# Transformer layer: mixed sparse attention, product-key experts and gated embedding tail

A Trainium2 kernel in raw Bass, and a series of changes to it. Each change is traced through the code, then its result is given.

The kernel runs one layer over four tiles of 128 tokens: a first norm, four attention branches, a gated merge added into `xs`, a second norm, product-key expert selection, and a tail with an embedding gate and a final norm. PE does the matmuls and transposes, ScalarE the activations and many PSUM copies, and VectorE the reductions, the top-k and the weighted row sums. GPSIMD gathers expert rows into eight slots, two of which are at first `xs` tiles saved to `xdram` beforehand, and SP streams weight blocks through rings. The first two tiles use gathered expert rows, while the last two run through dense score chunks and value chunks on PE. Each engine has its own instruction stream, and hand-placed semaphore counts order every exchange between them.

## The inputs

The reference program's inputs, by name, type and shape:

~~~text
x: float32 [1, 512, 1024]
p: float32 [1, 1, 512, 256]
g_mix: float32 [1, 1024]
w_in: float32 [1, 1024, 4120]
a_sink: float32 [1, 2, 4]
rel_bias: float32 [32, 16]
cmp_pos: float32 [1, 32, 64]
cmp_k_w1: float32 [1, 2048, 256]
cmp_k_w2: float32 [1, 256, 64]
cmp_v_w1: float32 [1, 2048, 256]
cmp_v_w2: float32 [1, 256, 64]
w_up_a: float32 [1, 512, 1024]
w_up_b: float32 [1, 512, 1024]
w_o: float32 [1, 1024, 1024]
g_ffn: float32 [1, 1024]
peer_wq: float32 [1, 1024, 2048]
peer_k1: float32 [1, 128, 128]
peer_k2: float32 [1, 128, 128]
peer_u: float32 [1, 16384, 1024]
peer_v: float32 [1, 16384, 1024]
g_ple: float32 [1, 1024]
w_ple_gate: float32 [1, 1024, 1024]
w_ple: float32 [1, 256, 1024]
g_final: float32 [1024]
~~~

## The kernel

This version passes the check below. Parts that the changes do not touch are left out, as marked.

~~~python
import math
from contextlib import ExitStack
import numpy as np
import concourse.bass as bass
from concourse import mybir
D = 1024
S = 512
P = 128
TILES = S // P
KC = D // P
HALF = 512
DH = 64
HEADS = 8
GROUPS = 2
REP = HEADS // GROUPS
BUCKETS, MAX_EXACT, MAX_DIST = 32, 16, 128
CMP_LEN, CMP_STRIDE, CMP_HID = 32, 16, 256
NCMP = S // CMP_STRIDE - CMP_LEN // CMP_STRIDE + 1
LPAIR = CMP_LEN // 2
PK = 128
PH = 8
TK = 16
COLS = PH * TK
PLE = 256
EPS = 1e-6
NEG = -1e30
SCALE = DH ** -0.5
RUNS = [(0, 1, 16), (1, 1, 8), (2, 1, 5), (3, 1, 4), (4, 1, 3), (5, 3, 2), (8, 8, 1)]
NCAND = sum(na * nb for _, na, nb in RUNS)
LOW_RUNS = [(0, 1, 0, 8), (1, 1, 0, 4), (2, 2, 0, 2), (4, 4, 0, 1)]
HIGH_RUNS = [(0, 1, 8, 16), (1, 1, 4, 8), (2, 1, 2, 5), (3, 1, 2, 4), (4, 1, 1, 3), (5, 3, 1, 2), (8, 8, 0, 1)]
NLOW = sum(na * (b1 - b0) for _, na, b0, b1 in LOW_RUNS)
ROW_LEN = [nb for _, na, nb in RUNS for _ in range(na)]
ROW_START = [sum(ROW_LEN[:r]) for r in range(TK)]
PICK_ORDER = [h * TK + k for h0, h1, k0 in ((0, 4, 0), (4, 8, 0), (0, 8, 8)) for h in range(h0, h1)
              for k in range(k0, k0 + 8)]
ZT = 13
NAT_COLS = 3 * 128 + 24
NATB = 4
B_NAT = ZT
B_W1 = B_NAT + NATB
B_MG = B_W1 + 8
# ... lines 43 to 48 left out
NBLK = B_WQ1 + 2 * PH
NPACK = B_UP1 + 2 * PH
RING = 5
SLOTS = 8
NG = 2
DT = (TILES - NG) * P
CHUNKS = PK
SRING = 4
WGRP = 4
WG = DT // WGRP
FIRST_MIX = 62
TURN_AT = 59
EARLY_DOTS = 126
STEP_ROWS = (2, 3)
LATE = 4
HT = 2 * P
def bucket_onehot():
    width = S + P
    out = np.zeros((BUCKETS + 1, width), np.float32)
    for y in range(width):
        dist = y - (P - 1)
        if dist < 0:
            out[BUCKETS, y] = 1.0
# ... lines 72 to 78 left out
def build(nc, a, out):
    f32, i32, u32 = mybir.dt.float32, mybir.dt.int32, mybir.dt.uint32
    ALU, ACT, AX = mybir.AluOpType, mybir.ActivationFunctionType, mybir.AxisListType
    V, T, A, G = nc.vector, nc.tensor, nc.scalar, nc.gpsimd
    ctx = ExitStack()
    with ctx:
        def sb(name, shape, dt=f32):
            return ctx.enter_context(nc.sbuf_tensor(name, shape, dt))
        def sem(name):
            return ctx.enter_context(nc.semaphore(name))
# ... lines 89 to 105 left out
        ARENA = 50176
        ar = sb("arena", [P, ARENA])
        def place(start, shape, dt=None):
            n = int(np.prod(shape))
            assert start + n <= ARENA, (start, shape)
            v = ar[:, start:start + n]
            if dt is not None:
                v = v.bitcast(dt)
            if len(shape) == 2:
                v = v.rearrange("p (a b) -> p a b", a=shape[0])
            if len(shape) == 3:
                v = v.rearrange("p (a b c) -> p a b c", a=shape[0], b=shape[1])
            return v, start + n
        XS, ODD, SRG = 40960, 45056, 46080
        H2 = 32768
        SL = H2 + 2 * D
        xs, _ = place(XS, [TILES, D])
        ring, _ = place(ODD, [RING, D])
        odd, _ = place(ODD, [D])
        stream, end = place(SRG, [SRING, D])
        assert end == ARENA
        early, _ = place(SL, [TILES, D])
        slots = [place(SL + i * D, [D])[0] for i in range(SLOTS - 2)] + [xs[:, t, :] for t in range(NG, TILES)]
        assert SL + (SLOTS - 2) * D <= XS
        mix_rows = sum(STEP_ROWS[s % 2] for s in range(WG + 1))
        early_sums = EARLY_DOTS + mix_rows - NG * COLS
        low_slots = NG * COLS + -(-early_sums // SLOTS) * SLOTS
        vslots = slots[:SLOTS - 2] + [place(H2 + i * D, [D])[0] for i in range(2)]
        def row_slot(n):
            return (slots if n < low_slots else vslots)[n % SLOTS]
        at = 0
        hT, at = place(at, [KC, S])
        oT, at = place(at, [2, REP, S])
        qk, at = place(at, [11, S])
# ... lines 140 to 215 left out
        psum = ctx.enter_context(nc.psum_tensor("psum", [P, 8, HALF], f32))
        ps = [psum[:, i, :] for i in range(8)]
        dot_rows = [psum[:, 2 * t:2 * t + 2, :].rearrange("p a b -> p (a b)") for t in range(NG)]
        def chunk_scores(c):
            return ps[6 + c % 2][:, 0:DT]
        def mix_bank(g):
            return ps[4 + g % 2]
# ... lines 223 to 226 left out
        rdram = nc.dram_tensor("bias_rows", (2 * HEADS, S + P), f32, kind="Internal").ap()
        xdram = nc.dram_tensor("late_rows", (TILES, P, D), f32, kind="Internal").ap()
# ... lines 229 to 315 left out
        PAIR = REP // 2
        BATCH = [(n, rh, br) for n in range(TILES) for rh in range(PAIR) for br in range(4)]
        SWA, SLC, WIN, CMP = range(4)
# ... lines 319 to 324 left out
        PAIRS = [0]
# ... lines 326 to 357 left out
            if b < B_WO1:
                return B_UP1 + b - B_WQ0
            if b < B_WQ1:
                return B_WO0 + b - B_WO1
            return B_UP1 + b - B_WQ1
        VALUE_BANK = (6, 4)
        def hidden(kv, hb):
            return ps[((1, 2), (7, 5))[kv][hb]][:, 0:GROUPS * NCMP]
        TAIL_W = 20
        FIRST_TAIL = 76
        ORDER = (0, 2, 3, 1)
        TURN_BANK = (2, 6, 2, 6)
        EMBED = (0, 4, 0, 4)
        block = ctx.enter_context(nc.Block())
        @block.sync
        def _(sp):
            for t in range(TILES):
                sp.dma_start(xs[:, t, :], a["x"][t * P:(t + 1) * P, :]).then_inc(x_loaded[t], 16)
            sp.dma_start(small[:, :], a["small"]).then_inc(consts_loaded, 16)
            sp.dma_start(relb[0:BUCKETS, :], a["rel_bias"]).then_inc(rel_loaded, 16)
            sp.dma_start(hot[:, :], a["hot"]).then_inc(rel_loaded, 16)
            for b in range(NBLK):
# ... lines 380 to 394 left out
                if b == B_WQ1 + RING - 1:
                    sp.wait_ge(wo_added, 2 * TILES)
                    for t in range(TILES):
                        sp.dma_start(xdram[t, :, :], xs[:, t, :]).then_inc(rows_stashed, 16)
            for i in range(2 * CHUNKS):
                if i < SRING:
                    sp.wait_ge(*used_up(NBLK - 1 - (NBLK - 2 - i) % RING))
                else:
                    sp.wait_ge(*stream_used(i - SRING))
                src = a["ut"][i, :, :] if i < CHUNKS else a["vd"][i - CHUNKS, :, :]
                sp.dma_start(stream[:, i % SRING, :], src).then_inc(stream_loaded[i % SRING], 16)
                if i == CHUNKS + SRING - 1:
                    sp.wait_ge(mix_made, WG)
                    for t in range(NG):
                        sp.dma_start(xs[:, t, :], xdram[t, :, :]).then_inc(rows_back, 16)
                piece, off = divmod(i - CHUNKS - TAIL_W, 4)
                if off == 0 and 0 <= piece < KC:
                    sp.wait_ge(values_made, 4 * piece + 4)
                    sp.dma_start(wpg[:, piece, :], a["w_pg"][:, piece, :]).then_inc(consts_loaded, 16)
                if off == 0 and KC <= piece < KC + 2:
                    sp.wait_ge(values_made, 4 * piece + 4)
                    sp.dma_start(wple[:, piece - KC, :], a["w_ple"][:, piece - KC, :]).then_inc(consts_loaded, 16)
                if i == CHUNKS + TAIL_W + 40:
                    sp.wait_ge(values_made, 44)
                    sp.dma_start(pT, a["pT"]).then_inc(consts_loaded, 16)
                if i == CHUNKS + TAIL_W + 44:
                    sp.wait_ge(values_made, 48)
                    sp.dma_start(gfin, a["g_final"]).then_inc(consts_loaded, 16)
            sp.wait_ge(row_used, low_slots)
            for t in range(NG, TILES):
                sp.dma_start(xs[:, t, :], xdram[t, :, :]).then_inc(rows_back, 16)
            for o, t in enumerate(ORDER):
                sp.wait_ge(tile_done, o + 1)
                sp.dma_start(out[t * P:(t + 1) * P, :], xs[:, t, :]).then_inc(out_stored, 16)
            sp.wait_ge(out_stored, 16 * TILES)
        @block.gpsimd
        def _(pool):
            G.memset(epsc[:, :], EPS).then_inc(pool_consts_set, 1)
            G.iota(iota[:, :], pattern=[[1, P]], base=0, channel_multiplier=0,
                   allow_small_or_imprecise_dtypes=True).then_inc(pool_consts_set, 1)
# ... lines 435 to 448 left out
            def gather(n):
# ... lines 450 to 458 left out
                if n == SLOTS - 2:
                    pool.wait_ge(rows_stashed, 16 * TILES)
                    pool.wait_ge(rows_normed, 2 * TILES)
                if n >= SLOTS:
                    pool.wait_ge(row_used, n - SLOTS + 1)
                if low_slots <= n < low_slots + SLOTS and n % SLOTS >= SLOTS - 2:
                    pool.wait_ge(dense_scores, CHUNKS)
                G.indirect_dma_start(out=row_slot(n), out_offset=None, in_=a["v"] if values else a["u"],
                                     in_offset=bass.IndirectOffsetOnAxis(ap=eidx[:, col:col + 1], axis=0)
# ... lines 468 to 471 left out
        def _(act):
            nac = [0]
            def after(ins):
                nac[0] += 1
                ins.then_inc(act_step, 1)
                act.wait_ge(act_step, nac[0])
            act.wait_ge(pool_consts_set, 1)
            def norm_rows(t, col, sq):
                after(A.activation(sq[t], xs[:, t, :], ACT.Square, accum_out=stat[:, col + t:col + t + 1]))
# ... lines 481 to 508 left out
            for kv in range(2):
                act.wait_ge(cmp_hidden_ready, kv + 1)
                for hb in range(2):
                    last = A.activation(gT[:, kv, hb, :], hidden(kv, hb), ACT.Gelu_apprx_tanh)
                last.then_inc(cmp_gelu_ready, 1)
            def pt_evac(i):
                n, rh, br = BATCH[i]
                rowsn = NCMP if br == CMP else P
                for q in range(PAIRS[i], PAIRS[i + 1]):
                    if q % 2 == 0:
                        act.wait_ge(probs_turned, q + 1)
                        if q >= 4:
                            act.wait_ge(values_added, q - 3)
                        A.activation(pts[0:rowsn, q % 4, :], ps[5 + q % 2][0:rowsn, :], ACT.Copy).then_inc(turned_out_act, 1)
            for i in range(len(BATCH) + 2):
                if i >= 2:
                    pt_evac(i - 2)
                if i < len(BATCH):
# ... lines 527 to 535 left out
                    if i % 2:
                        m, j = divmod(i // 2, 2)
                        act.wait_ge(gate_made, i // 2 + 1)
                        A.activation(gz[:, :, m, j * HT:(j + 1) * HT], ps[4].rearrange("p (h n) -> p h n", h=2),
                                     ACT.Copy).then_inc(gate_out, 1)
            act.wait_ge(gate_out, 2 * KC)
            for h in range(2):
                for m in range(0, KC, 2):
                    A.activation(gz[:, h, m:m + 2, :], gz[:, h, m:m + 2, :], ACT.Sigmoid).then_inc(gate_sig, 1)
            def peer_norm(t0, t1):
                for t in range(t0, t1):
                    act.wait_ge(wo_added, 2 * t + 2)
                    norm_rows(t, 8, hn)
                A.activation(stat[:, 12 + t0:12 + t1], stat[:, 8 + t0:8 + t1], ACT.Sqrt, scale=1.0 / D,
                             bias=epsc[:, :]).then_inc(rms_ready, 1)
            def turned_evac(h2T, h):
                for b in range(4):
                    act.wait_ge(rows_turned, KC + 4 * h + b + 1)
                    A.activation(h2T[:, 2 * b:2 * b + 2, :], ps[4 * h + b].rearrange("p (a b) -> p a b", a=2),
                                 ACT.Copy).then_inc(hT_ready, 1)
            def query_evac(h, p):
                act.wait_ge(query_ready, PH * h + p + 1)
                A.activation(qT[:, 2 * p:2 * p + 2, :], ps[4 + p % 2].rearrange("p (a b) -> p a b", a=2),
                             ACT.Copy).then_inc(query_out, 1)
            def score_evac(h, p):
                act.wait_ge(keyscores_ready, PH * h + p + 1)
                for t in range(2):
                    A.activation(s12[2 * h + t][:, 2 * p:2 * p + 2, :],
                                 ps[6 + p % 2][:, t * 2 * PK:(t + 1) * 2 * PK].rearrange("p (a b) -> p a b", a=2),
                                 ACT.Copy).then_inc(keyscores_out, 1)
            def heads_evac(h):
                for p in range(PH):
                    query_evac(h, p)
                    if p:
                        score_evac(h, p - 1)
                score_evac(h, PH - 1)
            def gate_exp(t):
                act.wait_ge(gate_args_ready, t + 1)
                A.activation(gdif[:, t, :], gdif[:, t, :], ACT.Exp).then_inc(gate_exps_ready, 1)
            def tail_norm(o):
                t = ORDER[o]
                act.wait_ge(sum_out, o + 1)
                A.activation(tjunk, xs[:, t, :], ACT.Square, accum_out=stat[:, 16 + t:17 + t]).then_inc(tail_rms, 1)
                act.wait_ge(tail_rms, 2 * o + 1)
                A.activation(stat[:, 32 + t:33 + t], stat[:, 16 + t:17 + t], ACT.Sqrt, scale=1.0 / D, bias=epsc[:, :]).then_inc(tail_rms, 1)
            def tail_gate(o):
                t = ORDER[o]
                act.wait_ge(tail_rrms, o + 1)
                for c in range(2):
                    act.wait_ge(tail_gate_made, 2 * o + c + 1)
                    A.activation(tsig[:, o % 2, c * HALF:(c + 1) * HALF], ps[TURN_BANK[o] + c], ACT.Sigmoid,
                                 scale=stat[:, 36 + t:37 + t]).then_inc(tail_gate_ready, 1)
            def tail_last_norm(o):
                t = ORDER[o]
                act.wait_ge(tail_added, o + 1)
                A.activation(tjunk, xs[:, t, :], ACT.Square, accum_out=stat[:, 20 + t:21 + t]).then_inc(final_rms, 1)
                act.wait_ge(final_rms, 2 * o + 1)
                A.activation(stat[:, 40 + t:41 + t], stat[:, 20 + t:21 + t], ACT.Sqrt, scale=1.0 / D, bias=epsc[:, :]).then_inc(final_rms, 1)
            peer_norm(0, 2)
            turned_evac(h2T0, 0)
            heads_evac(0)
            peer_norm(2, 4)
            turned_evac(h2T1, 1)
            heads_evac(1)
            gate_exp(0)
            gate_exp(1)
            def gelu_dots(t):
                act.wait_ge(row_used, COLS * (t + 1))
                A.activation(dots[:, t, :], dots[:, t, :], ACT.Gelu_apprx_tanh).then_inc(gelu_ready, 1)
            def dense_activate(c):
                late = WGRP * groups_before(c)
                sc = chunk_scores(c)
# ... lines 608 to 615 left out
            def copy_mix(g):
                c0 = first_copied(g)
                act.wait_ge(mix_made, g + 1)
                A.activation(mixed[:, c0:CHUNKS, WGRP * g:WGRP * (g + 1)],
                             mix_bank(g).rearrange("p (j c) -> p c j", j=WGRP)[:, c0:CHUNKS, :],
                             ACT.Copy).then_inc(mix_copied, 1)
            def part_hots(g):
                if g >= 2:
# ... lines 624 to 629 left out
            def gate_hots(g):
                act.wait_ge(hot2_apart, g + 1)
                for j in range(WGRP):
                    tok = WGRP * g + j
                    last = A.activation(hot2[:, g % 2, j, :], hot2[:, g % 2, j, :], ACT.Relu,
                                        scale=pickT[:, 3, tok:tok + 1], bias=pickT[:, 2, tok:tok + 1])
                last.then_inc(hot2_gated, 1)
            for c in range(CHUNKS):
                if c == 8:
                    act.wait_ge(experts_known, 3)
                if c == TURN_AT:
                    act.wait_ge(picks_turned, 2)
                    A.activation(pickT[:, 0:2, :], ps[4].rearrange("p (a b) -> p a b", a=2), ACT.Copy).then_inc(picks_out, 1)
                    A.activation(pickT[:, 2, :], ps[5][:, 0:DT], ACT.Copy).then_inc(picks_out, 1)
                    A.activation(pickT[:, 3, :], ps[5][:, 0:DT], ACT.Copy, scale=-1.0).then_inc(picks_out, 1)
                    act.wait_ge(picks_out, 3)
                g = c - FIRST_MIX
                if 1 <= g <= WG:
                    copy_mix(g - 1)
                if 0 <= g + 1 < WG:
                    if g == -1:
                        act.wait_ge(rows_stashed, 16 * TILES)
                    part_hots(g + 1)
                dense_activate(c)
                if 0 <= g + 1 < WG:
                    gate_hots(g + 1)
                if c == 40:
                    gate_exp(2)
                if c == 48:
                    gate_exp(3)
                if c == FIRST_MIX + 8:
                    gelu_dots(0)
            gelu_dots(1)
            act.wait_ge(values_made, 72)
            tail_norm(0)
            tail_gate(0)
            tail_last_norm(0)
            tail_norm(1)
            tail_norm(2)
            tail_gate(1)
            tail_norm(3)
            tail_last_norm(1)
            tail_gate(2)
            tail_last_norm(2)
            tail_gate(3)
            tail_last_norm(3)
        @block.vector
        def _(dve):
            ndv = [0]
            def after(ins):
                ndv[0] += 1
                ins.then_inc(dve_step, 1)
                dve.wait_ge(dve_step, ndv[0])
            V.memset(relb[BUCKETS:BUCKETS + 1, :], NEG).then_inc(mask_row_set, 1)
            def first_square(t):
                dve.wait_ge(x_loaded[t], 16)
                V.tensor_tensor_reduce(out=early[:, t, :], in0=xs[:, t, :], in1=xs[:, t, :], scale=1.0, scalar=0.0,
                                       op0=ALU.mult, op1=ALU.add, accum_out=stat[:, t:t + 1]).then_inc(squares_ready, 1)
            def first_norm(t):
                dve.wait_ge(rms_ready, t + 1)
                after(V.reciprocal(stat[:, 24 + t:25 + t], stat[:, 4 + t:5 + t]))
                V.tensor_scalar(early[:, t, :], xs[:, t, :], stat[:, 24 + t:25 + t], None, ALU.mult).then_inc(rows_normed, 1)
            first_square(1)
            first_norm(0)
# ... lines 694 to 728 left out
            def scores(i):
                n, rh, br = BATCH[i]
                if i >= 3:
                    dve.wait_ge(probs_turned, PAIRS[i - 2])
                if br == CMP:
                    dve.wait_ge(scores_ready, 4 * i + 4)
                    src = psum[:, 0:2, 0:2 * NCMP].rearrange("p g (r c) -> p g r c", r=2)
                    mask = cmask[:, n, :].unsqueeze(1).unsqueeze(1).broadcast_to([P, 2, 2, NCMP])
                    dst = sw[:, i % 3, :, 0:NCMP].rearrange("p (g r) c -> p g r c", g=2)
                    V.tensor_tensor(dst, src, mask, ALU.add).then_inc(scores_biased, 4)
                    dve.wait_ge(scores_biased, 4 * i + 4)
                    after(V.tensor_reduce(mx[:, i, :], sw[:, i % 3, :, 0:NCMP], AX.X, ALU.max))
                    V.tensor_scalar(nm[:, i, :], mx[:, i, :], NEG / 10, -1.0, ALU.max, ALU.mult).then_inc(max_ready, 1)
                    return
                w = P * len(key_tiles(n, br))
                for j in range(4):
                    rr, g = divmod(j, 2)
                    u = 2 * g + rr
                    h = g * REP + 2 * rh + rr
                    bias = (biasA if br == SWA else biasB)[:, h, w - 1::-1]
                    dve.wait_ge(scores_ready, 4 * i + j + 1)
                    V.tensor_tensor_reduce(out=sw[:, i % 3, u, 0:w], in0=ps[j][:, 0:w], in1=bias,
                                           scale=1.0, scalar=sink[:, h:h + 1] if br == SWA else NEG,
                                           op0=ALU.add, op1=ALU.max, accum_out=mx[:, i, u:u + 1]).then_inc(scores_biased, 1)
                dve.wait_ge(scores_biased, 4 * i + 4)
                ins = V.tensor_scalar(nm[:, i, :], mx[:, i, :], -1.0, None, ALU.mult)
                if br == SWA:
                    after(ins)
                    ins = V.tensor_tensor(by_group(esk[:, i, :]), heads_of(sink, rh), by_group(nm[:, i, :]), ALU.add)
                ins.then_inc(max_ready, 1)
# ... lines 759 to 780 left out
            def heads_evac(i):
                n, rh, br = BATCH[i]
                if br == CMP:
                    dve.wait_ge(values_added, PAIRS[i + 1])
                    V.tensor_copy(oT[:, :, 2 * rh:2 * rh + 2, n * P:(n + 1) * P],
                                  ps[7].rearrange("p (a r t) -> p a r t", a=2, r=2)).then_inc(heads_out, 1)
# ... lines 787 to 806 left out
                after(V.tensor_tensor(gz[:, h, m, :], gz[:, h, m, :], ps[4 + m % 4], ALU.mult))
                V.tensor_tensor(mT[:, m, h * HT:(h + 1) * HT], gz[:, h, m, 0:HT], gz[:, h, m, HT:2 * HT],
                                ALU.add).then_inc(merged, 1)
            def add_mixer(t):
                for c in range(2):
                    dve.wait_ge(wo_ready, 2 * t + c + 1)
                    V.tensor_tensor(xs[:, t, c * HALF:(c + 1) * HALF], xs[:, t, c * HALF:(c + 1) * HALF],
                                    ps[2 * (t % 2) + c][:, :], ALU.add).then_inc(wo_added, 1)
            def peer_norm(t0, t1):
                dve.wait_ge(rms_ready, TILES + 1 + (t0 > 0))
                after(V.reciprocal(stat[:, 28 + t0:28 + t1], stat[:, 12 + t0:12 + t1]))
                for t in range(t0, t1):
                    V.scalar_tensor_tensor(hn[t], xs[:, t, :], stat[:, 28 + t:29 + t], gffn,
                                           ALU.mult, ALU.mult).then_inc(rows_normed, 1)
            for m in range(KC):
                merge(0, m)
            add_mixer(0)
            add_mixer(1)
            merge(1, 0)
            dve.wait_ge(consts_loaded, 32)
            peer_norm(0, 2)
            for m in range(1, KC):
# ... lines 829 to 888 left out
            def number_low(t, half):
                number_experts(t, 4 * half, 4 * half + 4, 0, NLOW)
            def number_high(t, pair):
                number_experts(t, 2 * pair, 2 * pair + 2, 8, NCAND)
            def publish(t, h0, h1, k0, k1):
                V.tensor_copy(eidx[:, t * COLS:(t + 1) * COLS].rearrange("p (h k) -> p h k", h=PH)[:, h0:h1, k0:k1],
                              esel[:, h0:h1, k0:k1]).then_inc(experts_known, 1)
# ... lines 896 to 902 left out
            def gates(t):
                gd = gdif[:, t, :].rearrange("p (h k) -> p h k", h=PH)
                to = gate[:, t * COLS:(t + 1) * COLS] if t < NG else gateD[:, t - NG, :]
                dve.wait_ge(gate_exps_ready, t + 1)
                after(V.tensor_reduce(gsum, gd, AX.X, ALU.add))
                after(V.reciprocal(grec, gsum))
                last = V.tensor_tensor(to.rearrange("p (h k) -> p h k", h=PH), gd,
                                       grec.unsqueeze(2).broadcast_to([P, PH, TK]), ALU.mult)
                if t < NG:
                    after(last)
                else:
                    last.then_inc(dense_gates_ready, 1)
            def tail_scale(o):
                t = ORDER[o]
                dve.wait_ge(tail_rms, 2 * o + 2)
                V.reciprocal(stat[:, 36 + t:37 + t], stat[:, 32 + t:33 + t]).then_inc(tail_rrms, 1)
            def tail_turned(o):
                for c in range(2):
                    dve.wait_ge(tail_turned_pe, 2 * o + c + 1)
                    V.tensor_tensor(tT[:, o % 2, 4 * c:4 * c + 4, :], ps[TURN_BANK[o] + c].rearrange("p (a b) -> p a b", a=4),
                                    gple[:, 4 * c:4 * c + 4].unsqueeze(2).broadcast_to([P, 4, P]), ALU.mult).then_inc(tail_lhs_ready, 1)
            def tail_add(o):
                t = ORDER[o]
                dve.wait_ge(tail_embed_made, o + 1)
                for c in range(2):
                    dve.wait_ge(tail_gate_ready, 2 * o + c + 1)
                    last = V.tensor_tensor(tsig[:, o % 2, c * HALF:(c + 1) * HALF], tsig[:, o % 2, c * HALF:(c + 1) * HALF],
                                           ps[EMBED[o] + c], ALU.mult)
                after(last)
                V.tensor_tensor(xs[:, t, :], xs[:, t, :], tsig[:, o % 2, :], ALU.add).then_inc(tail_added, 1)
            def tail_out(o):
                t = ORDER[o]
                dve.wait_ge(final_rms, 2 * o + 2)
                after(V.reciprocal(stat[:, 44 + t:45 + t], stat[:, 40 + t:41 + t]))
                V.scalar_tensor_tensor(xs[:, t, :], xs[:, t, :], stat[:, 44 + t:45 + t], gfin,
                                       ALU.mult, ALU.mult).then_inc(tile_done, 1)
            def add_dense(t):
                if t == NG:
                    dve.wait_ge(rows_back, 16 * TILES)
                    dve.wait_ge(first_tile_made, 1)
                else:
                    dve.wait_ge(values_made, CHUNKS)
                for c in range(2):
                    b = VALUE_BANK[t - NG] + c
                    last = V.tensor_tensor(xs[:, t, c * HALF:(c + 1) * HALF], xs[:, t, c * HALF:(c + 1) * HALF], ps[b],
                                           ALU.add)
                last.then_inc(sum_out, 1)
            for p in range(PH):
                top_of_halves(0, p)
            pair_up(0)
            top_pairs(0)
            number_low(0, 0)
            publish(0, 0, 4, 0, 8)
            add_mixer(2)
            add_mixer(3)
            number_low(0, 1)
            number_high(0, 0)
            peer_norm(2, 4)
            for pair in range(1, 4):
                number_high(0, pair)
            publish(0, 4, 8, 0, 8)
            publish(0, 0, 8, 8, 16)
            def dot(t, k):
                n = t * COLS + k
                col = PICK_ORDER[k]
                dve.wait_ge(row_gathered[n % SLOTS], 16 * (n // SLOTS + 1))
                V.tensor_tensor_reduce(out=row_slot(n), in0=dot_rows[t], in1=row_slot(n),
                                       scale=1.0, scalar=0.0, op0=ALU.mult, op1=ALU.add,
                                       accum_out=dots[:, t, col:col + 1]).then_inc(row_used, 1)
            def weigh(t):
                dve.wait_ge(gelu_ready, t + 1)
# ... lines 974 to 977 left out
            def sum_early(k):
                n = NG * COLS + k
                w = wts[:, 0, PICK_ORDER[k]:PICK_ORDER[k] + 1]
                dve.wait_ge(row_gathered[n % SLOTS], 16 * (n // SLOTS + 1))
                dve.wait_ge(row_used, n)
                if k == 0:
                    V.tensor_scalar(early_sum, row_slot(n), w, None, ALU.mult).then_inc(row_used, 1)
                    return
                V.scalar_tensor_tensor(early_sum, row_slot(n), w, early_sum, ALU.mult, ALU.add).then_inc(row_used, 1)
            def accumulate(t, k):
                n = (NG + t) * COLS + k
# ... lines 989 to 992 left out
                if k == k0 + 1:
                    V.tensor_scalar(odd, row, w, None, ALU.mult).then_inc(row_used, 1)
                    return
                to = odd if (k - k0) % 2 else xs[:, t, :] if t else early_sum
                dve.wait_ge(row_used, n if k == k0 else n - 1)
                V.scalar_tensor_tensor(to, row, w, to, ALU.mult, ALU.add).then_inc(row_used, 1)
            def close(t):
                dve.wait_ge(row_used, (NG + t + 1) * COLS)
                if t == 0:
                    dve.wait_ge(rows_back, 16 * NG)
                    after(V.tensor_tensor(xs[:, t, :], xs[:, t, :], early_sum, ALU.add))
                V.tensor_tensor(xs[:, t, :], xs[:, t, :], odd, ALU.add).then_inc(sum_out, 1)
# ... lines 1005 to 1011 left out
            def apply_late(c):
                late = WGRP * groups_before(c)
                if late == 0:
                    return
                dve.wait_ge(dense_gelu, c + 1)
                dve.wait_ge(mix_copied, groups_before(c))
                V.tensor_tensor(mixed[:, c, 0:late], mixed[:, c, 0:late], late_gelu[:, c % LATE, 0:late],
                                ALU.mult).then_inc(late_applied, 1)
            def later_top(t, step):
                if step == 0:
                    pair_up(t)
                if step == 1:
                    top_pairs(t)
                if step == 2:
                    number_low(t, 0)
                    number_low(t, 1)
                if step == 3:
                    number_high(t, 0)
                    number_high(t, 1)
                if step == 4:
                    number_high(t, 2)
                    number_high(t, 3)
                    if t < NG:
                        publish(t, 0, PH, 0, TK)
                    else:
                        split(t)
            def make_hots(g):
                if g >= 2:
                    dve.wait_ge(mix_made, g - 1)
                V.tensor_tensor(hot1[:, g % 2, :, :], iota[:, :].unsqueeze(1).broadcast_to([P, WGRP, P]),
                                pickT[:, 0, WGRP * g:WGRP * (g + 1)].unsqueeze(2).broadcast_to([P, WGRP, P]),
                                ALU.is_equal).then_inc(hot1_ready, 1)
            for t in range(NG):
                V.tensor_copy(dot_rows[t], hn[t]).then_inc(dot_rows_ready, 1)
            dve.wait_ge(dot_rows_ready, NG)
            for k in range(EARLY_DOTS):
                dot(0, k)
                step, off = divmod(k, 4)
                if off == 2 and step < 5:
                    later_top(1, step)
                if off == 2 and 5 <= step < 13:
                    top_of_halves(1, step - 5)
                if off == 2 and 13 <= step < 18:
                    later_top(2, step - 13)
                if off == 2 and 18 <= step < 23:
                    later_top(3, step - 18)
                if k == 40:
                    gates(0)
                    gates(1)
                if k == 100:
                    gates(2)
                    gates(3)
            def take_row(n):
                if n < NG * COLS:
                    dot(*divmod(n, COLS))
                    return
                if n == NG * COLS:
                    weigh(0)
                sum_early(n - NG * COLS)
            dve.wait_ge(picks_out, 3)
            dve.wait_ge(rows_stashed, 16 * TILES)
            make_hots(0)
            taken = EARLY_DOTS
            for s in range(WG + 1):
                if s + 1 < WG:
                    make_hots(s + 1)
                if s >= 1:
                    apply_late(FIRST_MIX + s - 1)
                    apply_mix(s - 1)
                for n in range(taken, taken + STEP_ROWS[s % 2]):
                    take_row(n)
                taken += STEP_ROWS[s % 2]
            for c in range(FIRST_MIX + WG, CHUNKS):
                apply_late(c)
            for k in range(early_sums, COLS):
                accumulate(0, k)
            close(0)
            weigh(1)
            dve.wait_ge(sum_out, 1)
            for k in range(COLS):
                accumulate(1, k)
                if k == 8:
                    tail_scale(0)
                if k == 42:
                    tail_turned(0)
                if k == 62:
                    tail_add(0)
                if k == 72:
                    tail_out(0)
                if k == 120:
                    add_dense(2)
                if k == 122:
                    add_dense(3)
                    tail_scale(1)
                if k == 124:
                    tail_turned(1)
                if k == 126:
                    tail_scale(2)
            close(1)
            tail_turned(2)
            tail_add(1)
            tail_scale(3)
            tail_out(1)
            tail_turned(3)
            tail_add(2)
            tail_out(2)
            tail_add(3)
            tail_out(3)
        @block.tensor
        def _(pe):
            def arrive(b):
                pe.wait_ge(block_loaded[b % RING], 16 * (b // RING + 1))
# ... lines 1124 to 1126 left out
            for t in range(TILES):
                pe.wait_ge(rows_normed, t + 1)
                for k in range(KC):
                    last = T.transpose(ps[k][:, t * P:(t + 1) * P], early[:, t, k * P:(k + 1) * P], ident[:, :])
                    if t == TILES - 1:
                        last.then_inc(rows_turned, 1)
            for j in range(ZT):
                arrive(j)
# ... lines 1135 to 1212 left out
                def turn(x):
                    q = PAIRS[i] + x
                    if q >= 2:
                        ev, od = evac_counts(q - 2)
                        pe.wait_ge(turned_out_act, ev) if q % 2 == 0 else pe.wait_ge(turned_out_dve, od)
                    for u in range(4):
                        last = T.transpose(ps[5 + q % 2][0:keys, u * P:(u + 1) * P],
                                           sw[:, i % 3, u, x * P:x * P + keys], ident[:, :])
                    last.then_inc(probs_turned, 1)
# ... lines 1222 to 1249 left out
            def gate_part(i, part):
                m, k = i // 2, 4 * (i % 2) + part
                if k == 0:
                    arrive(B_MG + m)
                    if m:
                        pe.wait_ge(gate_out, m)
                last = T.matmul(ps[4], blk(B_MG + m)[:, k * P:(k + 1) * P], hT[:, k, :],
                                start=(k == 0), stop=(k == KC - 1))
                if k == KC - 1:
                    last.then_inc(gate_made, 1)
            pe.wait_ge(cmp_gelu_ready, 1)
            for i in range(2):
                queries_keys(i)
                for part in range(4):
                    gate_part(i, part)
            compress()
            pe.wait_ge(cmp_out, 1)
            for i in range(len(BATCH)):
                weigh_values(i)
            def up(h):
# ... lines 1270 to 1286 left out
                    for t in range(2):
                        for c in range(2):
                            last = T.matmul(ps[2 * t + c], mT[:, k, (2 * h + t) * P:(2 * h + t + 1) * P],
                                            blk(b0 + k)[:, c * HALF:(c + 1) * HALF], start=(k == 0), stop=(k == KC - 1))
                            if k == KC - 1:
                                last.then_inc(wo_ready, 1)
                    if k < KC - 1:
                        last.then_inc(wo_block_used, 1)
            def turn(h):
                pe.wait_ge(rows_normed, TILES + 2 * h + 2)
                for b in range(4):
                    for kk in range(2):
                        k = 2 * b + kk
                        for t in range(2):
                            last = T.transpose(ps[4 * h + b][:, (2 * kk + t) * P:(2 * kk + t + 1) * P],
                                               hn[2 * h + t][:, k * P:(k + 1) * P], ident[:, :])
                    last.then_inc(rows_turned, 1)
            def scores(h, p):
                pe.wait_ge(query_out, PH * h + p + 1)
                if PH * h + p >= 2:
                    pe.wait_ge(keyscores_out, 2 * (PH * h + p) - 2)
                for t in range(2):
                    for jj in range(2):
                        last = T.matmul(ps[6 + p % 2][:, (2 * t + jj) * PK:(2 * t + jj + 1) * PK],
                                        qT[:, 2 * p + jj, t * P:(t + 1) * P], pkeys[:, jj, :], start=True, stop=True)
                last.then_inc(keyscores_ready, 1)
# ... lines 1313 to 1341 left out
            def tail_turn(o):
                t = ORDER[o]
                pe.wait_ge(sum_out, o + 1)
                if o >= 2:
                    pe.wait_ge(tail_gate_ready, 2 * (o - 1))
                for c in range(2):
                    for k in range(4):
                        last = T.transpose(ps[TURN_BANK[o] + c][:, k * P:(k + 1) * P],
                                           xs[:, t, (4 * c + k) * P:(4 * c + k + 1) * P], ident[:, :])
                    last.then_inc(tail_turned_pe, 1)
            def tail_gate(o):
                pe.wait_ge(consts_loaded, 16 * 14)
                pe.wait_ge(tail_lhs_ready, 2 * o + 2)
                for c in range(2):
                    for k in range(KC):
                        last = T.matmul(ps[TURN_BANK[o] + c], tT[:, o % 2, k, :], wpg[:, k, c * HALF:(c + 1) * HALF],
                                        start=(k == 0), stop=(k == KC - 1))
                    last.then_inc(tail_gate_made, 1)
            def tail_embed(o):
                t = ORDER[o]
                if o == 0:
                    pe.wait_ge(sum_out, 1)
                if o == 1:
                    pe.wait_ge(sum_out, 3)
                if o >= 2:
                    pe.wait_ge(tail_added, o - 1)
                for c in range(2):
                    for k in range(2):
                        last = T.matmul(ps[EMBED[o] + c], pT[:, k, t * P:(t + 1) * P], wple[:, k, c * HALF:(c + 1) * HALF],
                                        start=(k == 0), stop=(k == 1))
                last.then_inc(tail_embed_made, 1)
            def next_block(i):
                pe.wait_ge(stream_loaded[i % SRING], 16 * (i // SRING + 1))
                return stream[:, i % SRING, :]
# ... lines 1376 to 1397 left out
            for c in range(CHUNKS):
# ... lines 1399 to 1406 left out
                if 0 <= c - FIRST_MIX < WG:
                    mix(c - FIRST_MIX)
            pe.wait_ge(dense_gelu, CHUNKS)
            pe.wait_ge(mix_applied, WG)
            pe.wait_ge(late_applied, CHUNKS - 1 - FIRST_MIX)
            def values(c, t):
                for h in range(2):
                    last = T.matmul(ps[VALUE_BANK[t] + h], mixed[:, c, t * P:(t + 1) * P],
                                    stream[:, c % SRING, h * HALF:(h + 1) * HALF],
                                    start=(c == 0), stop=(c == CHUNKS - 1))
                return last
            for c in range(CHUNKS - SRING):
                if c == FIRST_TAIL:
                    tail_turn(0)
                if c == FIRST_TAIL + 10:
                    tail_gate(0)
                    tail_embed(0)
                next_block(CHUNKS + c)
                values(c, 0)
                values(c, 1).then_inc(values_made, 1)
            for c in range(CHUNKS - SRING, CHUNKS):
                next_block(CHUNKS + c)
                last = values(c, 0)
            last.then_inc(first_tile_made, 1)
            for c in range(CHUNKS - SRING, CHUNKS):
                values(c, 1).then_inc(values_made, 1)
            tail_turn(1)
            tail_turn(2)
            tail_gate(1)
            tail_embed(1)
            tail_gate(2)
            tail_turn(3)
            tail_embed(2)
            tail_gate(3)
            tail_embed(3)
OUT_SHAPE = (1, S, D)
def lay_out(i):
    f = {k: np.asarray(v) for k, v in i.items()}
    w_in = f["w_in"][0]
    ar = np.arange
    def by_chunk(w, cols):
        return w[:, cols].reshape(KC, P, len(cols)).transpose(1, 0, 2).reshape(P, -1)
    q_a, k_a, v_a, q_b = 0, 512, 640, 768
    k_c, v_c, k_s, v_s, k_w, v_w, b_g, m_g = 1280, 1408, 1536, 1664, 1792, 1920, 2048, 2072
# ... lines 1451 to 1494 left out
def kernel(**inputs):
# ... lines 1496 to 1499 left out
    for name, v in lay_out(inputs).items():
        v = np.ascontiguousarray(v)
        arrays[f"in_{name}"] = v
        aps[name] = nc.dram_tensor(f"in_{name}", v.shape, mybir.dt.from_np(v.dtype), kind="ExternalInput").ap()
    out = nc.dram_tensor("out", (S, D), mybir.dt.float32, kind="ExternalOutput").ap()
# ... lines 1505 to 1508 left out
~~~

## The check

Each version is built for the chip and then run in the instruction-level simulator with its race detector on. The run must end, and the outputs must be finite and agree with the reference within bounds. A version can fail by a data race (a PSUM bank conflict among them), a semaphore race, a deadlock, NaN or inf, wrong values, a read of memory that it has not written, or a refusal by the build. The simulator fills memory that was never written with NaN and refuses most reads of bytes that still belong to an earlier tile.

## Change 1, to the kernel above

~~~diff
--- before.py
+++ after.py
@@ -1293,14 +1293,15 @@
                     if k < KC - 1:
                         last.then_inc(wo_block_used, 1)
             def turn(h):
-                pe.wait_ge(rows_normed, TILES + 2 * h + 2)
-                for b in range(4):
-                    for kk in range(2):
-                        k = 2 * b + kk
-                        for t in range(2):
+                for t in range(2):
+                    pe.wait_ge(rows_normed, TILES + 2 * h + t + 1)
+                    for b in range(4):
+                        for kk in range(2):
+                            k = 2 * b + kk
                             last = T.transpose(ps[4 * h + b][:, (2 * kk + t) * P:(2 * kk + t + 1) * P],
                                                hn[2 * h + t][:, k * P:(k + 1) * P], ident[:, :])
-                    last.then_inc(rows_turned, 1)
+                        if t:
+                            last.then_inc(rows_turned, 1)
             def scores(h, p):
                 pe.wait_ge(query_out, PH * h + p + 1)
                 if PH * h + p >= 2:
@@ -1418,7 +1419,7 @@
             for c in range(CHUNKS - SRING):
                 if c == FIRST_TAIL:
                     tail_turn(0)
-                if c == FIRST_TAIL + 10:
+                if c == FIRST_TAIL + 20:
                     tail_gate(0)
                     tail_embed(0)
                 next_block(CHUNKS + c)
~~~

The change makes `turn` transpose one tile at a time, each behind its own `rows_normed` wait, and moves the PE's `tail_gate(0)` and `tail_embed(0)` ten chunks later. Two things are to be checked: whether each bank is free at its first transpose and complete at its `rows_turned` increment, and whether nothing the PE needs before chunk `FIRST_TAIL + 20` depends on `tail_gate(0)` or `tail_embed(0)`.

In `turn(0)` the banks are 0 to 3, last read by the adds of `add_mixer(0)` and `add_mixer(1)`. ScalarE's `peer_norm(0, 2)` waits on `wo_added` at 2 and at 4 before its one Sqrt raises `rms_ready` to 5. VectorE waits for that 5, then writes `hn[0]` and raises `rows_normed` to 5, so the first tile's wait already covers all four adds. In `turn(1)` banks 4 to 7 were read by ScalarE's `heads_evac(0)`, which stands on its FIFO queue before the Sqrt behind count 7. The increments sit inside the loop over `b` under `if t:`, four per call. By the Trainium skill's "TensorE: Matmul & The Clock Gate", matmuls complete in program order, so each increment covers both tiles.

Chunks 76 to 95 write `ps[4]` to `ps[7]`, and after `tail_turn(0)` their only wait on PE is for a stream block. `tail_gate(0)` and `tail_embed(0)` feed `tail_add(0)`, where VectorE stands at `k == 62`. What they need comes earlier: `sum_out` 1 from `close(0)`, `tail_lhs_ready` 2 at `k == 42`, and the last constant load at block 192. Chunk 96 is below 124, so both calls run.

Verdict: it passes the check.

Result: the version passed the check.

## Change 2, to the kernel above

~~~diff
--- before.py
+++ after.py
@@ -1257,7 +1257,6 @@
                                 start=(k == 0), stop=(k == KC - 1))
                 if k == KC - 1:
                     last.then_inc(gate_made, 1)
-            pe.wait_ge(cmp_gelu_ready, 1)
             for i in range(2):
                 queries_keys(i)
                 for part in range(4):
~~~

The change removes the PE's wait on `cmp_gelu_ready` that stood before the loop of `queries_keys` and `gate_part`. Two things are to be checked: whether ScalarE's Gelu reads of `hidden(0, hb)` in `ps[1]` and `ps[2]` are ordered before the next PE writes to those banks, and whether `compress()` still reads `gT` only after the Gelu activations that write it.

`hidden(0, hb)` is `ps[1]` for `hb` 0 and `ps[2]` for `hb` 1. ScalarE's two Gelu activations read them once `cmp_hidden_ready` is 1, and the second raises `cmp_gelu_ready` to 1. VectorE's `scores(i)` reads `ps[j]`, j = 0 to 3, behind `scores_ready` at `4 * i + j + 1`, so PE's score matmuls of batch 0 fill `ps[0]` to `ps[3]`. `queries_keys(0)`, the query-key product of that batch, stands directly behind the deleted line. That line, at count 1, held PE until exactly these two reads had completed. With it gone, PE's score matmul into `ps[1]` can start while ScalarE still reads `ps[1]`.

`compress()` comes after the loop. The deleted wait covered only `kv = 0`, so some other wait must order `gT[:, 1]`, and ScalarE's FIFO queue puts the first Gelu pair before the second. This place does not decide.

The first one does. The Trainium skill's "PSUM — Partial Sum Buffer" states that a PE write and a ScalarE read on one bank and quadrant collide without arbitration, and here the Gelu input is overwritten as well.

Verdict: it fails with a data race.

Result: the version failed with a data race.

~~~text
PsumBankConflict: PSUM bank conflict (core 0): PE WRITE(psum) and the earlier Activation READ(psum) both use PSUM bank 1, partitions 0-31, and nothing orders them: the earlier instruction is Activation instruction #35 and engine PE is only synchronized with Activation instructions through #30. Two engines may not access one 2048-byte PSUM bank within the same 32-partition quadrant at the same time, reads included and whether or not their bytes overlap (here partitions 0-127 on Activation and 0-127 on PE): the bank is one single-ported RAM per partition and the hardware does not arbitrate. On trn2 the NEFF runs to completion and NRT reports TRAINIUM_NC_ERROR_TYPE_PSUM_COLLISION (NRT_EXEC_COMPLETED_WITH_ERR, code 1004), a colliding read can return corrupted data and a colliding Activation or DVE write is mostly dropped; measured for every pairing of a PE write, an Activation read or write and a DVE read or write in one block, clean across quadrants and across banks. Order the two with a semaphore wait, or put them on different banks. (neuron-cc's scheduler fences such pairs, in a pass concourse does not run; Tile serializes the accesses to each PSUM bank.)
[cut]
~~~

## Change 3, on top of change 1

~~~diff
--- before.py
+++ after.py
@@ -364,7 +364,7 @@
         def hidden(kv, hb):
             return ps[((1, 2), (7, 5))[kv][hb]][:, 0:GROUPS * NCMP]
         TAIL_W = 20
-        FIRST_TAIL = 76
+        FIRST_TAIL = 80
         ORDER = (0, 2, 3, 1)
         TURN_BANK = (2, 6, 2, 6)
         EMBED = (0, 4, 0, 4)
@@ -407,6 +407,10 @@
                     sp.wait_ge(mix_made, WG)
                     for t in range(NG):
                         sp.dma_start(xs[:, t, :], xdram[t, :, :]).then_inc(rows_back, 16)
+                if i == CHUNKS + FIRST_TAIL:
+                    sp.wait_ge(row_used, low_slots)
+                    for t in range(NG, TILES):
+                        sp.dma_start(xs[:, t, :], xdram[t, :, :]).then_inc(rows_back, 16)
                 piece, off = divmod(i - CHUNKS - TAIL_W, 4)
                 if off == 0 and 0 <= piece < KC:
                     sp.wait_ge(values_made, 4 * piece + 4)
@@ -420,9 +424,6 @@
                 if i == CHUNKS + TAIL_W + 44:
                     sp.wait_ge(values_made, 48)
                     sp.dma_start(gfin, a["g_final"]).then_inc(consts_loaded, 16)
-            sp.wait_ge(row_used, low_slots)
-            for t in range(NG, TILES):
-                sp.dma_start(xs[:, t, :], xdram[t, :, :]).then_inc(rows_back, 16)
             for o, t in enumerate(ORDER):
                 sp.wait_ge(tile_done, o + 1)
                 sp.dma_start(out[t * P:(t + 1) * P, :], xs[:, t, :]).then_inc(out_stored, 16)
@@ -546,8 +547,8 @@
                 for t in range(t0, t1):
                     act.wait_ge(wo_added, 2 * t + 2)
                     norm_rows(t, 8, hn)
-                A.activation(stat[:, 12 + t0:12 + t1], stat[:, 8 + t0:8 + t1], ACT.Sqrt, scale=1.0 / D,
-                             bias=epsc[:, :]).then_inc(rms_ready, 1)
+                    A.activation(stat[:, 12 + t:13 + t], stat[:, 8 + t:9 + t], ACT.Sqrt, scale=1.0 / D,
+                                 bias=epsc[:, :]).then_inc(rms_ready, 1)
             def turned_evac(h2T, h):
                 for b in range(4):
                     act.wait_ge(rows_turned, KC + 4 * h + b + 1)
@@ -655,7 +656,7 @@
                     gate_hots(g + 1)
                 if c == 40:
                     gate_exp(2)
-                if c == 48:
+                if c == 54:
                     gate_exp(3)
                 if c == FIRST_MIX + 8:
                     gelu_dots(0)
@@ -667,8 +668,8 @@
             tail_norm(1)
             tail_norm(2)
             tail_gate(1)
+            tail_last_norm(1)
             tail_norm(3)
-            tail_last_norm(1)
             tail_gate(2)
             tail_last_norm(2)
             tail_gate(3)
@@ -813,9 +814,9 @@
                     V.tensor_tensor(xs[:, t, c * HALF:(c + 1) * HALF], xs[:, t, c * HALF:(c + 1) * HALF],
                                     ps[2 * (t % 2) + c][:, :], ALU.add).then_inc(wo_added, 1)
             def peer_norm(t0, t1):
-                dve.wait_ge(rms_ready, TILES + 1 + (t0 > 0))
-                after(V.reciprocal(stat[:, 28 + t0:28 + t1], stat[:, 12 + t0:12 + t1]))
                 for t in range(t0, t1):
+                    dve.wait_ge(rms_ready, TILES + t + 1)
+                    after(V.reciprocal(stat[:, 28 + t:29 + t], stat[:, 12 + t:13 + t]))
                     V.scalar_tensor_tensor(hn[t], xs[:, t, :], stat[:, 28 + t:29 + t], gffn,
                                            ALU.mult, ALU.mult).then_inc(rows_normed, 1)
             for m in range(KC):
@@ -955,10 +956,9 @@
             publish(0, 0, 4, 0, 8)
             add_mixer(2)
             add_mixer(3)
+            peer_norm(2, 4)
             number_low(0, 1)
-            number_high(0, 0)
-            peer_norm(2, 4)
-            for pair in range(1, 4):
+            for pair in range(4):
                 number_high(0, pair)
             publish(0, 4, 8, 0, 8)
             publish(0, 0, 8, 8, 16)
@@ -1078,9 +1078,10 @@
                 if s >= 1:
                     apply_late(FIRST_MIX + s - 1)
                     apply_mix(s - 1)
-                for n in range(taken, taken + STEP_ROWS[s % 2]):
+                more = STEP_ROWS[s % len(STEP_ROWS)]
+                for n in range(taken, taken + more):
                     take_row(n)
-                taken += STEP_ROWS[s % 2]
+                taken += more
             for c in range(FIRST_MIX + WG, CHUNKS):
                 apply_late(c)
             for k in range(early_sums, COLS):
@@ -1094,24 +1095,26 @@
                     tail_scale(0)
                 if k == 42:
                     tail_turned(0)
-                if k == 62:
+                if k == 84:
                     tail_add(0)
-                if k == 72:
+                if k == 90:
                     tail_out(0)
-                if k == 120:
+                if k == 106:
                     add_dense(2)
-                if k == 122:
+                if k == 108:
                     add_dense(3)
                     tail_scale(1)
-                if k == 124:
+                if k == 110:
                     tail_turned(1)
-                if k == 126:
                     tail_scale(2)
+                if k == 112:
+                    tail_turned(2)
+                if k == 122:
+                    tail_add(1)
+                if k == 125:
+                    tail_out(1)
             close(1)
-            tail_turned(2)
-            tail_add(1)
             tail_scale(3)
-            tail_out(1)
             tail_turned(3)
             tail_add(2)
             tail_out(2)
@@ -1433,13 +1436,13 @@
                 values(c, 1).then_inc(values_made, 1)
             tail_turn(1)
             tail_turn(2)
+            tail_embed(1)
             tail_gate(1)
-            tail_embed(1)
             tail_gate(2)
             tail_turn(3)
             tail_embed(2)
+            tail_embed(3)
             tail_gate(3)
-            tail_embed(3)
 OUT_SHAPE = (1, S, D)
 def lay_out(i):
     f = {k: np.asarray(v) for k, v in i.items()}
~~~

The change moves the reload of the last two `xs` tiles into the stream loop, signals `rms_ready` per tile, and reorders the tail work on three engines. Two things are to be checked: whether `row_used` can reach `low_slots` while SP holds back later stream blocks, and whether every wait of `tail_add(1)` and `tail_out(1)` can be met before `close(1)`.

`WG` is 64, so the loop over `s` has 65 steps and takes 33 * 2 + 32 * 3 = 162 rows. With `EARLY_DOTS` = 126 that makes 288, equal to `low_slots`. These rows run beside score chunks up to 125, fed by stream blocks below 128. SP waits at `i == 208` after issuing block 208, so it holds back only blocks from 209 on, and `row_used` reaches 288. `row_slot` uses `xs` only for rows below 288, so both tiles are free, and `rows_back` goes from 32 to 64.

`rms_ready` counts 5 to 8, matched by VectorE's `TILES + t + 1`. In the tail, k = 106 and 108 raise `sum_out` to 2 and 3. That releases `tail_norm(1)`, `tail_norm(2)`, `tail_turn(1)`, `tail_turn(2)` and `tail_embed(1)`. `tail_turned(1)` at 110 brings `tail_lhs_ready` to 4 for `tail_gate(1)`, so `tail_gate_ready` reaches 4 and `tail_add(1)` at 122 runs. `tail_last_norm(1)` now precedes `tail_norm(3)`, the one that needs `close(1)`, so `final_rms` reaches 4 and `tail_out(1)` at 125 runs.

Verdict: it passes the check.

Result: the version passed the check.
